# Gated two-branch attention, cross-attention and squared-ReLU MLP layer

A Trainium2 kernel in raw Bass, and a series of changes to it. Each change is traced through the code, then its result is given.

Weight chunks stream by DMA into six `raw` slots; ACT rounds each into `w_hi`, a ring of four, and DVE subtracts to leave the remainder in `w_lo`, which lies over `raw`. The tensor engine sums three products of high and low parts in PSUM and raises `w_used` in chunk order. Two gated attention branches, an attention over `mem` and an MLP follow one another, and the MLP runs its steps partly in `Fori` loops of `PER` steps. The MLP forms sums of weight and activation blocks (`t_sum`, `forms`), which ACT and DVE split again into `t_hi`, `t_lo`, `f_hi` and `f_lo` with two slots each. Many buffers share SBUF bytes through `over=`, and counted semaphores order the engines.

## The inputs

The reference program's inputs, by name, type and shape:

~~~text
x: float32 [1, 256, 1024]
mem: float32 [1, 256, 1024]
g_mix: float32 [1, 1024]
w_in: float32 [1, 1024, 5120]
w_br_moba: float32 [1, 512, 1024]
w_br_sb: float32 [1, 512, 1024]
w_out: float32 [1, 1024, 1024]
g_cross: float32 [1, 1024]
g_mem: float32 [1, 1024]
w_xq: float32 [1, 1024, 512]
w_xkv: float32 [1, 1024, 1024]
w_xo: float32 [1, 512, 1024]
g_mlp: float32 [1, 1024]
w_up: float32 [1, 1024, 4096]
w_down: float32 [1, 4096, 1024]
g_final: float32 [1024]
~~~

## The kernel

This version passes the check below. Parts that the changes do not touch are left out, as marked.

~~~python
import concourse.bass as bass
from concourse import mybir
from contextlib import ExitStack
P = 128
def weight_chunks(width, xw, d, ff):
    qkv, at = 3 * width, {}
    cols = [("w_in", 0, 8, base + 256 * j, 256) for base in (0, qkv) for j in range(4)]
    cols += [("w_in", 4 * j, 4, base, 512) for base in (2 * width, qkv + 2 * width) for j in range(2)]
    at["gate"] = len(cols)
    cols += [("w_in", 0, 8, 2 * qkv + 256 * j, 256) for j in range(2 * d // 256)]
    mem_k = [("w_xkv", 0, 8, 256 * j, 256) for j in range(2)]
    mem_v = [("w_xkv", 4 * j, 4, xw, 512) for j in range(2)]
    at["mem_k0"] = len(cols)
    cols += [mem_k[0]]
    at["branch"] = len(cols)
    cols += [(w, 0, 4, 512 * n, 512) for n in range(2) for w in ("w_br_moba", "w_br_sb")]
    at["out"] = len(cols)
    cols += [("w_out", 2 * j, 2, 0, 1024) for j in range(4)]
    at["mem_k1"], at["mem_v0"], at["xq"], at["mem_v1"] = (len(cols) + j for j in (0, 1, 2, 4))
    cols += [mem_k[1], mem_v[0]] + [("w_xq", 0, 8, 256 * j, 256) for j in range(2)] + [mem_v[1]]
    at["xo"] = len(cols)
    cols += [("w_xo", 2 * j, 2, 0, 1024) for j in range(2)]
# ... lines 23 to 31 left out
def hybrid_layer(nc, x, xT, mem, memT, gains, g_final, weights, ff, out):
    fp32, f32r = mybir.dt.float32, mybir.dt.float32r
    ACT, ALU = mybir.ActivationFunctionType, mybir.AluOpType
    AX = mybir.AxisListType.X
    SEQ, D = x.shape[1], x.shape[2]
    TOK = SEQ // P
    KT = D // P
    HEADS, DH = 8, 64
    WIDTH = HEADS * DH
    XH, XDH = 4, 128
    XW = XH * XDH
    RING, RAW = 4, 6
    CH = 2048
    PAIRS = ff // (2 * P)
    EPS, NEG = 1e-6, -1e30
# ... lines 47 to 49 left out
    MK = [at_chunk["mem_k0"], at_chunk["mem_k1"]]
    MV = [at_chunk["mem_v0"], at_chunk["mem_v1"]]
    LAST = len(chunks) - 1
    BODY = 12
    PER = BODY // 2
    ITERS = (PAIRS - 4) // PER
# ... lines 56 to 58 left out
    def up_chunk(u):
        return UP0 + max(2 * u - 1, 0)
    def down_chunk(u):
        return min(UP0 + 2 * u + 2, LAST)
# ... lines 63 to 66 left out
    H = 512
    X_PIECES = [(0, 1), (1, 2), (2, 4), (4, 6), (6, 8)]
    PIECES = [(0, *p) for p in X_PIECES] + [(1, k, k + 2) for k in range(0, 8, 2)] + [(2, 0, 4), (2, 4, 8)]
    def piece_no(i):
        return sum(k1 < KT for _, _, k1 in PIECES[:i + 1])
    ctx = ExitStack()
    with ctx:
        at = [(nc.sbuf_base + 31) // 32 * 32]
        def place(name, shape, dt=fp32, over=None):
            size = 4
            for s in shape[1:]:
                size *= s
            offset = at[0] if over is None else over
            t = nc.alloc_sbuf_tensor_at(name, shape, dt, offset=offset)
            if over is None:
                at[0] += (size + 31) // 32 * 32
            return t, offset
        def sb(name, shape, dt=fp32, over=None):
            return place(name, shape, dt, over)[0]
        def sem(name):
            return ctx.enter_context(nc.semaphore(name))
        raw, o = place("raw", [P, RAW, CH])
        w_lo = sb("w_lo", [P, RAW, CH], f32r, over=o)
        w_hi = sb("w_hi", [P, RING, CH], f32r)
        res = sb("res", [P, TOK, D])
        hT_hi = sb("hT_hi", [P, KT, SEQ], f32r)
        hT_lo = sb("hT_lo", [P, KT, SEQ], f32r)
        mT_hi, o = place("mT_hi", [P, KT, SEQ], f32r)
        t_hi = sb("t_hi", [P, 2, 4 * 512], f32r, over=o)
        mT_lo = sb("mT_lo", [P, KT, SEQ], f32r)
        qkT, o = place("qkT", [P, 16, SEQ])
        zeros = sb("zeros", [P, P], over=o)
        xT_raw = sb("xT_raw", [P, KT, SEQ], over=o + 8192)
        mixT_hi = sb("mixT_hi", [P, KT, SEQ], f32r, over=o)
        mixT_lo = sb("mixT_lo", [P, KT, SEQ], f32r, over=o + 8192)
        xqT = sb("xqT", [P, XH, SEQ], over=o)
        t_sum = sb("t_sum", [P, 2, 4 * 512], over=o)
        t_lo = sb("t_lo", [P, 2, 4 * 512], f32r, over=o)
        v_tok, o = place("v_tok", [P, TOK, 2 * WIDTH])
        mkT = sb("mkT", [P, XH, SEQ], over=o)
        mv_tok = sb("mv_tok", [P, TOK, XW], over=o + 4096)
        gfin = sb("gfin", [P, D], over=o)
        gateT, o = place("gateT", [P, 16, SEQ])
        xs = sb("xs", [P, TOK, D], over=o)
        memT_raw = sb("memT_raw", [P, KT, SEQ], over=o)
        mem_tok = sb("mem_tok", [P, TOK, D], over=o + 8192)
        aT_hi, o = place("aT_hi", [P, 8, SEQ], f32r)
        f_hi = sb("f_hi", [P, 2, 8 * P], f32r, over=o)
        aT_lo, o = place("aT_lo", [P, 8, SEQ], f32r)
        f_lo = sb("f_lo", [P, 2, 8 * P], f32r, over=o)
        alibi, o = place("alibi", [P, HEADS, SEQ])
        mo_u = sb("mo_u", [P, 2, 384])
        mo_pT = sb("mo_pT", [P, 2, 384])
        sb_aT = sb("sb_aT", [P, 2, 384])
        sb_t, o_t = place("sb_t", [P, 2, 384])
        sp_hi = sb("sp_hi", [P, 2, 384], f32r, over=o_t)
        sb_sp, o_sp = place("sb_sp", [P, 2, 384])
        sp_lo = sb("sp_lo", [P, 2, 384], f32r, over=o_sp)
        gated_a = sb("gated_a", [P, 2, 512], over=o)
        gated_b = sb("gated_b", [P, 2, 512], over=o + 4096)
# ... lines 127 to 129 left out
        p1_copy = sb("p1_copy", [P, 512], over=o + 2048)
        forms = sb("forms", [P, 8 * P], over=o + 4096)
        scratch = sb("scratch", [P, 4, 512], over=o + 8192)
        v_form = sb("v_form", [P, 512], over=o + 16384)
        w_form = sb("w_form", [P, 512], over=o + 18432)
        ident = sb("ident", [P, P])
        neg_ones_r = sb("neg_ones_r", [P, P], f32r)
        neg_ones = neg_ones_r[:, :].bitcast(fp32)
        ident_r = sb("ident_r", [P, P], f32r)
        neg_tri_r = sb("neg_tri_r", [P, P], f32r)
        future_r = sb("future_r", [P, 2, P], f32r)
        gT = sb("gT", [P, 32])
        rstd_diag = sb("rstd_diag", [P, SEQ])
        rstd_row = sb("rstd_row", [P, 2, SEQ])
        mem_row = sb("mem_row", [P, 2, SEQ])
        half = sb("half", [P, 2])
        neg_rstd = sb("neg_rstd", [P, 2])
        stat = sb("stat", [P, 5, 2])
        var = sb("var", [P, 5, 2])
        rstd = sb("rstd", [P, 5, 2])
        mo_max = sb("mo_max", [P, 4])
        mo_nmax = sb("mo_nmax", [P, 4])
        mo_sum = sb("mo_sum", [P, 4])
        mo_rsum = sb("mo_rsum", [P, 4])
# ... lines 154 to 158 left out
        x_rsum = sb("x_rsum", [P, XH, 2])
        assert at[0] <= nc.sbuf_usable_end
        X, MEM, X1, X2, X3 = range(5)
        G_MIX, G_CROSS, G_MEM, G_MLP = range(0, 32, 8)
        banks = ctx.enter_context(nc.psum_tensor("bank", [P, 8, 512], fp32))
        bank = [banks[:, i, :] for i in range(8)]
        MO_S, MO_PT, SB_Z, ATT_O = (2, 3), (6, 3), (4, 5), 7
        WARM_UP = 8
        V_BANKS, MV_BANKS, X_S, X_PT = ((0, 1), (6, 7)), (5, 2), (0, 1, 3, 6), (7, 4, 3, 6)
        X_ROW_BANK, MEM_ROW_BANK = 7, 1
        P3, P4, P5, P2, P1, P6, P7 = 1, 2, 3, 5, 4, 6, 7
        X3_BANKS = (P4, P5, P2, P3)
        def UP_BANK(u):
            return 1 if u == 1 else 0
# ... lines 173 to 186 left out
        NAMES = {X: "x", MEM: "mem", X1: "x1", X2: "x2"}
# ... lines 188 to 212 left out
        def _(sp):
            def load(c, slot, used=None):
                if used is not None:
                    sp.wait_ge(w_used, used)
                sp.dma_start(raw[:, slot, :], weights[bass.ds(c, 1), :, :].rearrange("c p n -> (c p) n"))\
                    .then_inc(raw_in[slot], 16)
            def load_piece(i):
                c, k0, k1 = PIECES[i]
                cols = slice(k0 * 256, k1 * 256)
                sp.dma_start(raw[:, c, cols], weights[c, :, cols]).then_inc(raw_in[c] if k1 == KT else piece_in[i], 16)
            for q, (k0, k1) in enumerate(X_PIECES):
                sp.dma_start(xT_raw[:, k0:k1, :], xT[:, k0:k1, :]).then_inc(xT_in[q], 16)
# ... lines 225 to 242 left out
            sp.wait_ge(x_av, XH)
            sp.dma_start(gfin[:, :], g_final.rearrange("(a d) -> a d", a=1).to_broadcast([P, D])).then_inc(gfin_in, 16)
            for t in range(TOK):
                sp.wait_ge(fin, t + 1)
# ... lines 247 to 251 left out
        def _(pool):
            steps = [0]
            def step(ins):
                steps[0] += 1
                ins.then_inc(pool_step, 1)
                pool.wait_ge(pool_step, steps[0])
# ... lines 258 to 261 left out
            def rsqrt(n, t0=0, t1=TOK):
                step(nc.gpsimd.tensor_scalar(var[:, n, t0:t1], stat[:, n, t0:t1], 1.0 / D, EPS, ALU.mult, ALU.add))
                nc.gpsimd.tensor_tensor(rstd[:, n, t0:t1], var[:, n, t0:t1], half[:, t0:t1], ALU.pow)\
                    .then_inc(rstd_ready, 1)
# ... lines 266 to 296 left out
        T_AT = {X1: [(b, m) for b in (0, 1, 6, 7) for m in range(2)],
                X2: [(0, 0), (1, 0), (7, 0), (4, 0), (2, 0), (2, 1), (3, 0), (3, 1)]}
        def t_tile(n, k):
            b, m = T_AT[n][k]
            return bank[b][:, SEQ * m:SEQ * m + SEQ]
        def bank_full(n, k):
            return 1 + max(j for j in range(KT) if T_AT[n][j][0] == T_AT[n][k][0])
        def flat(t):
            return t.rearrange("p b t -> p (b t)")
        @block.scalar
        def _(act):
# ... lines 308 to 310 left out
            def split_hi(slot, rslot, arrived, used):
                act.wait_ge(raw_in[rslot], arrived)
                if used is not None:
                    act.wait_ge(w_used, used)
                copy(w_hi[:, slot, :], raw[:, rslot, :], ACT.Copy).then_inc(w_hi_ready, 1)
            def split(c):
                split_hi(c % RING, c % RAW, 16 * (c // RAW + 1), c - RING + 1 if c >= RING else None)
            def high_T(n, k, dst, g):
                act.wait_ge(transposed[n], bank_full(n, k))
                copy(dst[:, k, :], t_tile(n, k), ACT.Copy, scale=gT[:, g + k:g + k + 1]).then_inc(hi_done[n], 1)
            def high_in(n, k, dst, whole, g):
                copy(dst[:, k, :], whole[:, k, :], ACT.Copy, scale=gT[:, g + k:g + k + 1])\
                    .then_inc(hi_done[n], 1)
            def split_piece(i):
                c, k0, k1 = PIECES[i]
                cols = slice(k0 * 256, k1 * 256)
                act.wait_ge(raw_in[c] if k1 == KT else piece_in[i], 16)
                copy(w_hi[:, c, cols], raw[:, c, cols], ACT.Copy)\
                    .then_inc(w_hi_ready if k1 == KT else piece_hi, 1)
            act.wait_ge(gains_in, 16)
            for q, (k0, k1) in enumerate(X_PIECES):
# ... lines 332 to 343 left out
            def v_out(b):
                act.wait_ge(w_used, 10 + 2 * b)
                for t in range(TOK):
                    copy(v_tok[:, t, b * WIDTH:(b + 1) * WIDTH], bank[V_BANKS[b][t]][:, :], ACT.Copy,
                         scale=rstd[:, X, t:t + 1]).then_inc(v_evac, 1)
            def att_high(p):
                act.wait_ge(sb_av, p + 1)
                copy(aT_hi[:, p:p + 5:4, :], bank[ATT_O].rearrange("p (b q) -> p b q", b=2), ACT.Copy)\
                    .then_inc(att_hi, 1)
            def softplus_exp(p):
# ... lines 354 to 368 left out
                act.wait_ge(sb_raw, p + 1)
                copy(sp_hi[:, :, :], sb_sp[:, :, :], ACT.Copy).then_inc(sp_hi_done, 1)
            act.wait_ge(memT_in, 16)
            split(12)
# ... lines 373 to 381 left out
            for p in range(HEADS // 2):
# ... lines 383 to 390 left out
                split(GATE0 + 2 * p + 5)
            act.wait_ge(gate_evac, 8)
            for n in range(2):
                for b in range(2):
# ... lines 395 to 398 left out
            for j in range(4):
                act.wait_ge(mixed, j + 1)
                copy(flat(mixT_hi[:, 2 * j:2 * j + 2, :]), gated_a[:, j % 2, :], ACT.Copy).then_inc(mix_hi, 1)
                if j == 1:
                    split(25)
# ... lines 404 to 414 left out
            for j in range(2):
                act.wait_ge(w_used, XQ0 + j + 1)
                copy(flat(xqT[:, 2 * j:2 * j + 2, :]), bank[(7, 4)[j]][:, :], ACT.Copy).then_inc(xq_evac, 1)
                if j == 0:
                    split(34)
# ... lines 420 to 425 left out
                last.then_inc(x_exp, 1)
            act.wait_ge(w_used, MV[1] + 1)
            act.wait_ge(rstd_ready, 2)
            for t in range(TOK):
                copy(mv_tok[:, t, :], bank[MV_BANKS[t]][:, :], ACT.Copy, scale=rstd[:, MEM, t:t + 1])\
                    .then_inc(mv_evac, 1)
            split(35)
            for p in range(2):
                act.wait_ge(x_av, 2 * p + 2)
                copy(flat(aT_hi[:, 2 * p:2 * p + 2, :]), bank[p][:, :], ACT.Copy).then_inc(xo_hi, 1)
            def arrived(c, i):
                act.wait_ge(raw_in[c % RAW], 16 * (BODY // RAW) * i + 16 * (c // RAW + 1))
            def high_up(u, i=0):
                c = up_chunk(u)
                arrived(c, i)
                act.wait_ge(w_used, BODY * i + (c - RING + 1))
                copy(w_hi[:, c % RING, :], raw[:, c % RAW, :], ACT.Copy).then_inc(up_hi, 1)
            def high_down(u, i=0, cols=3 * H):
                c = down_chunk(u)
                arrived(c, i)
                act.wait_ge(w_used, BODY * i + (c - RING + 1))
                copy(w_hi[:, c % RING, 0:cols], raw[:, c % RAW, 0:cols], ACT.Copy).then_inc(down_hi, 1)
            def high_t13(u, i=0):
                act.wait_ge(t_made, 3 * PER * i + (3 * u + 1))
                if u >= 2:
                    act.wait_ge(w_used, BODY * i + (down_chunk(u - 2) + 1))
                copy(t_hi[:, u % 2, 0:2 * H], t_sum[:, u % 2, 0:2 * H], ACT.Copy).then_inc(t13_hi, 1)
            def high_t24(u, i=0):
                act.wait_ge(t_made, 3 * PER * i + (3 * u + 3))
                copy(t_hi[:, u % 2, 2 * H:4 * H], t_sum[:, u % 2, 2 * H:4 * H], ACT.Copy).then_inc(t24_hi, 1)
            def square_relu(u, i=0):
                act.wait_ge(w_used, BODY * i + (up_chunk(u) + 1))
                copy(relu[:, :], bank[UP_BANK(u)][:, :], ACT.Relu).then_inc(u_relu, 1)
                if u >= 1:
                    act.wait_ge(f_lo_done, PER * i + u)
                act.wait_ge(u_relu, PER * i + (u + 1))
                copy(forms[:, 0:4 * P], relu[:, :], ACT.Square).then_inc(u_sq, 1)
            def high_forms(u, i=0, made=3, upto=8):
                act.wait_ge(s_made, 3 * PER * i + (3 * u + made))
                copy(f_hi[:, u % 2, 0:upto * P], forms[:, 0:upto * P], ACT.Copy).then_inc(f_hi_done, 1)
            def mlp_step(u, i=0):
                high_forms(u - 1, i)
                high_t13(u, i)
                high_down(u, i)
                square_relu(u, i)
                high_t24(u, i)
                high_up(u + 2, i)
            high_up(0)
            high_up(1)
            high_down(0)
            for k in range(KT):
                high_T(X2, k, hT_hi, G_MLP)
            high_t13(0)
            high_t24(0)
            square_relu(0)
            high_up(2)
            mlp_step(1)
            act.wait_ge(x2_ready, TOK)
            for t in range(TOK):
                copy(xs[:, t, :], res[:, t, :], ACT.Square, accum_out=stat[:, X2, t:t + 1]).then_inc(x2_sumsq, 1)
            with act.Fori(0, ITERS) as i:
                for u in range(2, 2 + PER):
                    mlp_step(u, i)
            u = PAIRS - 2
            high_forms(u - 1)
            high_t13(u)
            high_down(u)
            square_relu(u)
            high_t24(u)
            high_down(u + 1, cols=4 * H)
            high_forms(u)
            square_relu(u + 1)
            high_forms(u + 1, made=1, upto=6)
            act.wait_ge(p_done, 1)
            copy(p1_copy[:, :], bank[P1][:, :], ACT.Copy).then_inc(p1_out, 1)
            for t in range(TOK):
                for c in range(2):
# ... lines 503 to 506 left out
            act.wait_ge(rstd_ready, 5)
            copy(xs[:, 1, D // 2:D], xs[:, 1, D // 2:D], ACT.Copy, scale=rstd[:, X3, 1:2]).then_inc(fin_act, 1)
        @block.vector
        def _(dve):
            steps = [0]
            def step(ins):
                steps[0] += 1
                ins.then_inc(dve_step, 1)
                dve.wait_ge(dve_step, steps[0])
            sub = ALU.subtract
            def low(dst, whole, high):
                return nc.vector.tensor_tensor(dst, whole, high.bitcast(fp32), sub)
            def split_lo(slot, rslot, hi):
                dve.wait_ge(w_hi_ready, hi)
                low(w_lo[:, rslot, :], raw[:, rslot, :], w_hi[:, slot, :]).then_inc(w_lo_ready, 1)
            def split(c):
                split_lo(c % RING, c % RAW, c + 1)
            def low_T(n, k, hi, lo, g):
                dve.wait_ge(hi_done[n], bank_full(n, k))
                nc.vector.scalar_tensor_tensor(lo[:, k, :], t_tile(n, k), gT[:, g + k:g + k + 1],
                                               hi[:, k, :].bitcast(fp32), ALU.mult, sub).then_inc(lo_done[n], 1)
            def sum_squares(scratch, src, n, t):
                return nc.vector.tensor_tensor_reduce(out=scratch, in0=src, in1=src, scale=1.0, scalar=0.0,
                                                      op0=ALU.mult, op1=ALU.add, accum_out=stat[:, n, t:t + 1])
            def low_in(n, k, hi, lo, whole, g):
                dve.wait_ge(hi_done[n], k + 1)
                nc.vector.scalar_tensor_tensor(lo[:, k, :], whole[:, k, :], gT[:, g + k:g + k + 1],
                                               hi[:, k, :].bitcast(fp32), ALU.mult, sub).then_inc(lo_done[n], 1)
            def split_piece(i):
                c, k0, k1 = PIECES[i]
                cols = slice(k0 * 256, k1 * 256)
                dve.wait_ge(*((w_hi_ready, c + 1) if k1 == KT else (piece_hi, piece_no(i))))
                low(w_lo[:, c, cols], raw[:, c, cols], w_hi[:, c, cols])\
                    .then_inc(w_lo_ready if k1 == KT else piece_lo, 1)
            def diagonal(n, rows):
                dve.wait_ge(rstd_ready, rows)
                for t in range(TOK):
                    last = nc.vector.tensor_scalar(rstd_diag[:, t * P:(t + 1) * P], ident[:, :], rstd[:, n, t:t + 1],
                                                   -1.0, ALU.mult, ALU.mult)
                last.then_inc(diag_ready, 1)
            def spread(dst, b, rows):
                dve.wait_ge(row_done, rows)
                for j in range(2):
                    last = nc.vector.tensor_copy(dst[:, j, :], bank[b][:, 0:SEQ])
                last.then_inc(row_ready, 1)
            nc.vector.memset(zeros[:, :], 0.0).then_inc(zeros_ready, 1)
            dve.wait_ge(gains_in, 16)
            for q, (k0, k1) in enumerate(X_PIECES):
                for k in range(k0, k1):
                    low_in(X, k, hT_hi, hT_lo, xT_raw, G_MIX)
                split_piece(q)
            for i in range(len(X_PIECES), len(PIECES)):
                split_piece(i)
            split(3)
            dve.wait_ge(x_in[1], 16)
            sum_squares(xs[:, 1, :], res[:, 1, :], X, 1).then_inc(sumsq_dve, 1)
            dve.wait_ge(ident_ready, 1)
            diagonal(X, 1)
            split(4)
            spread(rstd_row, X_ROW_BANK, 1)
            dve.wait_ge(row_ready, 1)
            for c in range(8):
                dve.wait_ge(w_used, c + 1)
                nc.vector.scalar_tensor_tensor(flat(qkT[:, 2 * c:2 * c + 2, :]), bank[c][:, :],
                                               DH ** -0.5 if c % 4 < 2 else 1.0, flat(rstd_row[:, :, :]),
                                               ALU.mult, ALU.mult).then_inc(qk_evac, 1)
                split(c + 5)
            dve.wait_ge(mem_in, 16)
            for t in range(TOK):
                last = sum_squares(mem_tok[:, t, :], mem_tok[:, t, :], MEM, t)
            last.then_inc(sumsq_dve, 1)
            def att_low(p):
                dve.wait_ge(att_hi, p + 1)
                low(aT_lo[:, p:p + 5:4, :], bank[ATT_O].rearrange("p (b q) -> p b q", b=2), aT_hi[:, p:p + 5:4, :])\
                    .then_inc(att_lo, 1)
            def scores(p):
# ... lines 583 to 591 left out
                step(last)
                nc.vector.tensor_scalar(mo_nmax[:, :], mo_max[:, :], -1.0, None, ALU.mult).then_inc(mo_biased, 1)
                dve.wait_ge(sb_ln, p + 1)
                nc.vector.scalar_tensor_tensor(sb_sp[:, :, :], banks[:, SB_Z[0]:SB_Z[1] + 1, 0:384], 0.0, sb_t[:, :, :],
# ... lines 596 to 608 left out
            split(13)
            for k in range(KT):
                low_in(MEM, k, mT_hi, mT_lo, memT_raw, G_MEM)
                if k == KT // 2:
                    split(14)
            split(15)
            spread(mem_row, MEM_ROW_BANK, 2)
            def gate_out(h):
                dve.wait_ge(w_used, GATE0 + h + 1)
                nc.vector.tensor_tensor(flat(gateT[:, 2 * h:2 * h + 2, :]), bank[h % 2][:, :],
                                        flat(rstd_row[:, :, :]), ALU.mult).then_inc(gate_evac, 1)
            dve.wait_ge(lo_done[MEM], KT)
            for p in range(HEADS // 2):
                gate_out(2 * p)
                dve.wait_ge(mo_t, p + 1)
                if p:
                    dve.wait_ge(sb_av, p)
                for i in range(2):
                    last = nc.vector.tensor_copy(mo_pT[:, i, :], bank[MO_PT[i]][:, 0:384])
                last.then_inc(mo_pt, 1)
                split(GATE0 + 2 * p + 4)
                if p + 1 < HEADS // 2:
                    scores(p + 1)
                gate_out(2 * p + 1)
                att_low(p)
                split(GATE0 + 2 * p + 5)
            split(24)
            def mem_k_out(i, b):
                dve.wait_ge(row_ready, 2)
                dve.wait_ge(w_used, MK[i] + 1)
                nc.vector.tensor_tensor(flat(mkT[:, 2 * i:2 * i + 2, :]), bank[b][:, :], flat(mem_row[:, :, :]),
                                        ALU.mult).then_inc(mk_evac, 1)
            mem_k_out(0, 3)
            for j in range(4):
                n, jj = j // 2, j % 2
                dve.wait_ge(w_used, BR0 + 2 * n + 1)
                dve.wait_ge(sig_ready, 2 * n + 1)
                if j >= 2:
                    dve.wait_ge(mix_hi, j - 1)
                nc.vector.tensor_tensor(gated_a[:, jj, :], bank[4 * n + jj][:, :], flat(gateT[:, 2 * j:2 * j + 2, :]),
                                        ALU.mult)
                dve.wait_ge(w_used, BR0 + 2 * n + 2)
                dve.wait_ge(sig_ready, 2 * n + 2)
                step(nc.vector.tensor_tensor(gated_b[:, jj, :], bank[4 * n + 2 + jj][:, :],
                                             flat(gateT[:, 8 + 2 * j:10 + 2 * j, :]), ALU.mult))
                nc.vector.tensor_tensor(gated_a[:, jj, :], gated_a[:, jj, :], gated_b[:, jj, :], ALU.add)\
                    .then_inc(mixed, 1)
# ... lines 656 to 663 left out
            def wait_tile(t, c, n, used):
                i = 2 * t + c
                dve.wait_ge(*((tile_done, 3 * n + i + 1) if i < 3 else (w_used, used)))
            def add_residual(n, used, banks, done):
                for t in range(TOK):
                    for c in range(2):
                        wait_tile(t, c, n, used)
                        s = res[:, t, 512 * c:512 * c + 512]
                        last = nc.vector.tensor_tensor(s, bank[banks[2 * t + c]][:, :], s, ALU.add)
                    last.then_inc(done, 1)
# ... lines 674 to 686 left out
            for h in range(XH):
# ... lines 688 to 690 left out
                nc.vector.scalar_tensor_tensor(x_bias[:, h, :], x_max[:, h, :], -1.0, x_scale[:, :], ALU.mult,
                                               ALU.mult).then_inc(x_biased, 1)
                if h == 1:
                    split(34)
# ... lines 695 to 704 left out
            for p in range(2):
                dve.wait_ge(xo_hi, p + 1)
                low(flat(aT_lo[:, 2 * p:2 * p + 2, :]), bank[p][:, :], flat(aT_hi[:, 2 * p:2 * p + 2, :]))\
                    .then_inc(xo_lo, 1)
            split(35)
            def low_up(u, i=0):
                c = up_chunk(u)
                dve.wait_ge(up_hi, PER * i + (u + 1))
                low(w_lo[:, c % RAW, :], raw[:, c % RAW, :], w_hi[:, c % RING, :]).then_inc(up_lo, 1)
            def low_down(u, a, b, made, i=0):
                c = down_chunk(u)
                dve.wait_ge(down_hi, PER * i + (u + 1))
                dve.wait_ge(t_made, 3 * PER * i + made)
                cols = slice(H * a, H * b)
                low(w_lo[:, c % RAW, cols], raw[:, c % RAW, cols], w_hi[:, c % RING, cols]).then_inc(down_lo, 1)
            def blocks(t, n):
                return t.rearrange("p (b n) -> p b n", n=n)
            def sum_t13(u, i=0):
                c = down_chunk(u)
                dve.wait_ge(raw_in[c % RAW], 16 * (BODY // RAW) * i + 16 * (c // RAW + 1))
                if u >= 2:
                    dve.wait_ge(w_used, BODY * i + (down_chunk(u - 2) + 1))
                b = raw[:, c % RAW, :]
                b12 = b[:, H * B12:H * B12 + H].rearrange("p (a n) -> p a n", a=1).to_broadcast([P, 2, H])
                nc.vector.tensor_tensor(blocks(t_sum[:, u % 2, 0:2 * H], H), blocks(b[:, 0:2 * H], H), b12, ALU.add)\
                    .then_inc(t_made, 1)
            def sum_t(u, t, b, t_in, made, i=0):
                c = down_chunk(u)
                dve.wait_ge(t_made, 3 * PER * i + made)
                nc.vector.tensor_tensor(t_sum[:, u % 2, H * t:H * t + H], raw[:, c % RAW, H * b:H * b + H],
                                        t_sum[:, u % 2, H * t_in:H * t_in + H], ALU.add).then_inc(t_made, 1)
            def sum_t2(u, i=0):
                sum_t(u, T2, B22, T1, 3 * u + 1, i)
            def sum_t4(u, i=0):
                sum_t(u, T4, B21, T2, 3 * u + 2, i)
            def low_t13(u, i=0):
                dve.wait_ge(t13_hi, PER * i + (u + 1))
                dve.wait_ge(t_made, 3 * PER * i + (3 * u + 2))
                low(t_lo[:, u % 2, 0:2 * H], t_sum[:, u % 2, 0:2 * H], t_hi[:, u % 2, 0:2 * H]).then_inc(t_lo_done, 1)
            def low_t24(u, i=0):
                dve.wait_ge(t24_hi, PER * i + (u + 1))
                dve.wait_ge(t_made, 3 * PER * i + (3 * u + 3))
                low(t_lo[:, u % 2, 2 * H:4 * H], t_sum[:, u % 2, 2 * H:4 * H], t_hi[:, u % 2, 2 * H:4 * H])\
                    .then_inc(t_lo_done, 1)
            def form(n, of):
                return forms[:, n * P:n * P + of * P]
            def form_s31(u, i=0):
                dve.wait_ge(u_sq, PER * i + (u + 1))
                a21 = form(A21, 1).rearrange("p (a n) -> p a n", a=1).to_broadcast([P, 2, P])
                nc.vector.tensor_tensor(blocks(form(S3, 2), P), a21, blocks(form(A11, 2), P), sub).then_inc(s_made, 1)
            def form_s2(u, i=0):
                dve.wait_ge(s_made, 3 * PER * i + (3 * u + 1))
                nc.vector.tensor_tensor(form(S2, 1), form(A11, 1), form(S1, 1), sub).then_inc(s_made, 1)
            def form_s4(u, i=0):
                dve.wait_ge(s_made, 3 * PER * i + (3 * u + 2))
                nc.vector.tensor_tensor(form(S4, 1), form(A12, 1), form(S2, 1), sub).then_inc(s_made, 1)
            def low_forms(u, i=0, upto=8):
                dve.wait_ge(f_hi_done, PER * i + (u + 1))
                low(f_lo[:, u % 2, 0:upto * P], forms[:, 0:upto * P], f_hi[:, u % 2, 0:upto * P])\
                    .then_inc(f_lo_done, 1)
            def mlp_step(u, i=0):
                sum_t13(u, i)
                low_forms(u - 1, i)
                sum_t2(u, i)
                low_up(u + 1, i)
                sum_t4(u, i)
                low_down(u, B11, B22 + 1, 3 * u + 2, i)
                low_t13(u, i)
                form_s31(u, i)
                low_down(u, B21, B21 + 1, 3 * u + 3, i)
                form_s2(u, i)
                low_t24(u, i)
                form_s4(u, i)
            low_up(0)
            low_up(1)
            add_residual(1, XO0 + 2, (2, 3, 5, 6), x2_ready)
            for k in range(KT):
                low_T(X2, k, hT_hi, hT_lo, G_MLP)
            sum_t13(0)
            sum_t2(0)
            sum_t4(0)
            low_down(0, B11, B22 + 1, 2)
            low_t13(0)
            form_s31(0)
            low_down(0, B21, B21 + 1, 3)
            form_s2(0)
            low_t24(0)
            form_s4(0)
            mlp_step(1)
            with dve.Fori(0, ITERS) as i:
                for u in range(2, 2 + PER):
                    mlp_step(u, i)
            dve.wait_ge(x2_sumsq, TOK)
            step(nc.vector.tensor_scalar(var[:, X2, :], stat[:, X2, :], 1.0 / D, EPS, ALU.mult, ALU.add))
            step(nc.vector.reciprocal(rstd[:, X2, :], var[:, X2, :]))
            step(nc.vector.tensor_scalar(neg_rstd[:, :], rstd[:, X2, :], -1.0, None, ALU.mult))
            u = PAIRS - 2
            mlp_step(u)
            low_forms(u)
            u = PAIRS - 1
            low_down(u, 0, 4, 3 * u)
            dve.wait_ge(u_sq, u + 1)
            a = blocks(forms[:, :], P)
            nc.vector.tensor_tensor(a[:, D1:D2 + 1, :], a[:, A11:A12 + 1:2, :], a[:, A21:A22 + 1:2, :], sub)                .then_inc(s_made, 1)
            low_forms(u, upto=6)
            def add_p(t, c, src, scale):
                s = res[:, t, 512 * c:512 * c + 512]
                return nc.vector.scalar_tensor_tensor(s, src, scale[:, t:t + 1], s, ALU.mult, ALU.add)
            r2, n2 = rstd[:, X2, :], neg_rstd[:, :]
            dve.wait_ge(p1_out, 1)
            dve.wait_ge(p_done, 3)
            nc.vector.tensor_tensor(v_form[:, :], p1_copy[:, :], bank[P6][:, :], sub).then_inc(v_made, 1)
            add_p(1, 0, p1_copy[:, :], r2)
            dve.wait_ge(v_made, 1)
            nc.vector.tensor_tensor(w_form[:, :], v_form[:, :], bank[P7][:, :], sub).then_inc(v_made, 1)
            add_p(1, 1, v_form[:, :], n2).then_inc(v_made, 1)
            dve.wait_ge(v_made, 2)
            add_p(0, 0, w_form[:, :], r2)
            step(add_p(0, 1, w_form[:, :], n2))
            def x3(t, c):
                wait_tile(t, c, 2, LAST + 1)
                add_p(t, c, bank[X3_BANKS[2 * t + c]][:, :], r2).then_inc(x3_ready, 1)
                if (t, c) == (0, 1):
                    step(add_p(1, 1, bank[P5][:, :], r2))
            def gain(t, c):
                s = slice(512 * c, 512 * c + 512)
                dve.wait_ge(x3_ready, TOK * t + c + 1)
                nc.vector.tensor_tensor(xs[:, t, s], res[:, t, s], gfin[:, s], ALU.mult).then_inc(gained, 1)
            def normed(t, cols):
                dve.wait_ge(gained, 2 * t + 2)
                dve.wait_ge(rstd_ready, 4 + t)
                nc.vector.tensor_scalar(xs[:, t, cols], xs[:, t, cols], rstd[:, X3, t:t + 1], None, ALU.mult)\
                    .then_inc(fin, 1)
            dve.wait_ge(gfin_in, 16)
            for t in range(TOK):
                for c in range(2):
# ... lines 841 to 846 left out
        def _(pe):
            mm, tr = nc.tensor.matmul, nc.tensor.transpose
            def weights_T(c, xh, xl, k0, nk, outs, used, kt_wait=None, between=None):
# ... lines 850 to 855 left out
                for k, m in order:
# ... lines 857 to 861 left out
                    wh, wl = w_hi[:, c % RING, at_:at_ + P], w_lo[:, c % RAW, at_:at_ + P]
                    first = k == 0 and (m == 0 or not kt_wait)
                    for n, (w, v) in enumerate(((wh, xh), (wh, xl), (wl, xh))):
                        last = mm(outs[m], w, v[:, k0 + k, :], start=first and n == 0, stop=k == nk - 1 and n == 2,
# ... lines 866 to 884 left out
            def halves(b):
                return [bank[b][:, 0:SEQ], bank[b][:, SEQ:2 * SEQ]]
            def transpose_stream(n, src, ready):
                for t in range(TOK):
                    pe.wait_ge(ready, t + 1)
                    for k in range(KT):
                        last = tr(t_tile(n, k)[:, t * P:(t + 1) * P], src[:, t, k * P:(k + 1) * P], ident[:, :])
                        if t == TOK - 1:
                            last.then_inc(transposed[n], 1)
# ... lines 894 to 896 left out
            def pieces_of(c):
                def wait(k):
                    if c == 0:
                        pe.wait_ge(lo_done[X], k + 1)
                    for i, (chunk, k0, k1) in enumerate(PIECES):
                        if (chunk, k0) == (c, k):
                            pe.wait_ge(*((w_lo_ready, c + 1) if k1 == KT else (piece_lo, piece_no(i))))
                return wait
            def spread_rstd(b, n):
                pe.wait_ge(masks_ready, 1)
                pe.wait_ge(diag_ready, n)
                mm(bank[b][:, 0:SEQ], neg_ones, rstd_diag[:, :], start=True, stop=True).then_inc(row_done, 1)
            for c in range(8):
                if c == X_ROW_BANK:
                    pe.wait_ge(row_ready, 1)
                weights_T(c, hT_hi, hT_lo, 0, KT, halves(c), c + 1 if c > 2 else None,
                          pieces_of(c) if c <= 2 else None,
# ... lines 914 to 948 left out
            def gate(h, m):
                c = GATE0 + h
                for kk in range(KT):
                    a = kk * 256 + m * P
                    wh, wl = w_hi[:, c % RING, a:a + P], w_lo[:, c % RAW, a:a + P]
                    for n, (w, v) in enumerate(((wh, hT_hi), (wh, hT_lo), (wl, hT_hi))):
                        last = mm(halves(h % 2)[m], w, v[:, kk, :], start=kk == 0 and n == 0,
                                  stop=kk == KT - 1 and n == 2)
                return last
            def attended(p):
                o = bank[ATT_O]
                for b, a_ in enumerate((mo_pT, sb_aT)):
                    if b == 1:
                        pe.wait_ge(sb_exp, p + 1)
                    for kt, (qa, qb, ka, kb) in enumerate(((0, 256, 0, 256), (128, 256, 256, 384))):
                        for i in range(2):
                            v0 = b * WIDTH + DH * (2 * p + i)
                            last = mm(o[DH * i:DH * i + DH, SEQ * b + qa:SEQ * b + qb], v_tok[:, kt, v0:v0 + DH],
                                      a_[:, i, ka:kb], start=b == 0 and kt == 0, stop=kt == 1, skip_group_check=True)
                last.then_inc(sb_av, 1)
            for p in range(HEADS // 2):
# ... lines 970 to 972 left out
                else:
                    pe.wait_ge(gate_evac, 2 * p - 1)
                pe.wait_ge(w_lo_ready, GATE0 + 2 * p + 1)
                gate(2 * p, 0)
# ... lines 977 to 993 left out
                t.then_inc(mo_t, 1)
                pe.wait_ge(*((gate_evac, 2 * p) if p else (row_ready, 2)))
                pe.wait_ge(w_lo_ready, GATE0 + 2 * p + 2)
                gate(2 * p + 1, 0)
# ... lines 998 to 1005 left out
            weights_T(MK[0], mT_hi, mT_lo, 0, KT, halves(3), MK[0] + 1)
            pe.wait_ge(gate_evac, 8)
            pe.wait_ge(att_lo, 4)
            for n in range(2):
# ... lines 1010 to 1031 left out
            def cross_scores(p):
                pe.wait_ge(xq_evac, p + 1)
                for h in (2 * p, 2 * p + 1):
                    for t in range(TOK):
                        last = mm(bank[X_S[h]][:, SEQ * t:SEQ * t + SEQ], xqT[:, h, t * P:(t + 1) * P], mkT[:, h, :],
                                  start=True, stop=True)
                    last.then_inc(x_s, 1)
# ... lines 1039 to 1062 left out
            def up(u, i=0, kt_wait=None):
                pe.wait_ge(up_lo, PER * i + (u + 1))
                if u >= 2:
                    pe.wait_ge(u_relu, PER * i + u)
                weights_T(up_chunk(u), hT_hi, hT_lo, 0, KT, halves(UP_BANK(u)), None, kt_wait)
# ... lines 1068 to 1086 left out
            def down_plain(u):
# ... lines 1088 to 1091 left out
                for p, pairs in ((P4, ((A21, B11), (A22, B21))), (P5, ((A21, B12), (A22, B22))),
                                 (P2, ((A11, B11), (A12, B21))), (P3, ((D1, B12), (D2, B22)))):
                    for k, (a, n) in enumerate(pairs):
                        sh, sl = f_hi[:, b, a * P:a * P + P], f_lo[:, b, a * P:a * P + P]
                        for j, (s, w) in enumerate(((sh, wh), (sh, wl), (sl, wh))):
                            last = mm(bank[p], s, w[:, n * H:n * H + H], start=False, stop=(k, j) == (1, 2),
                                      skip_group_check=True)
                    last.then_inc(w_used if p == P3 else tile_done, 1)
            up(0, kt_wait=lambda k: pe.wait_ge(lo_done[X2], k + 1))
            up(1)
# ... lines 1102 to 1110 left out
def kernel(**inputs):
# ... lines 1112 to 1114 left out
    def transposed(a):
        return a[0].T.reshape(-1, P, a.shape[1]).transpose(1, 0, 2)
# ... lines 1117 to 1128 left out
    for name, a in laid_out.items():
        a = np.ascontiguousarray(a)
        arrays[f"in_{name}_dram"] = a
        args.append(nc.dram_tensor(f"in_{name}_dram", a.shape, mybir.dt.from_np(a.dtype), kind="ExternalInput").ap())
    shape = inputs["x"].shape
    out = nc.dram_tensor("out_dram", shape, mybir.dt.float32, kind="ExternalOutput").ap()
# ... lines 1135 to 1137 left out
~~~

## The check

Each version is built for the chip and then run in the instruction-level simulator with its race detector on. The run must end, and the outputs must be finite and agree with the reference within bounds. A version can fail by a data race (a PSUM bank conflict among them), a semaphore race, a deadlock, NaN or inf, wrong values, a read of memory that it has not written, or a refusal by the build. The simulator fills memory that was never written with NaN and refuses most reads of bytes that still belong to an earlier tile.

## Change 1, to the kernel above

~~~diff
--- before.py
+++ after.py
@@ -786,10 +786,11 @@
             low_down(0, B11, B22 + 1, 2)
             low_t13(0)
             form_s31(0)
+            form_s2(0)
+            form_s4(0)
             low_down(0, B21, B21 + 1, 3)
-            form_s2(0)
             low_t24(0)
-            form_s4(0)
+            low_forms(0)
             mlp_step(1)
             with dve.Fori(0, ITERS) as i:
                 for u in range(2, 2 + PER):
@@ -800,13 +801,14 @@
             step(nc.vector.tensor_scalar(neg_rstd[:, :], rstd[:, X2, :], -1.0, None, ALU.mult))
             u = PAIRS - 2
             mlp_step(u)
+            low_down(u + 1, 0, 2, 3 * u + 3)
             low_forms(u)
             u = PAIRS - 1
-            low_down(u, 0, 4, 3 * u)
+            low_down(u, 2, 4, 3 * u)
+            dve.wait_ge(gfin_in, 16)
             dve.wait_ge(u_sq, u + 1)
             a = blocks(forms[:, :], P)
             nc.vector.tensor_tensor(a[:, D1:D2 + 1, :], a[:, A11:A12 + 1:2, :], a[:, A21:A22 + 1:2, :], sub)                .then_inc(s_made, 1)
-            low_forms(u, upto=6)
             def add_p(t, c, src, scale):
                 s = res[:, t, 512 * c:512 * c + 512]
                 return nc.vector.scalar_tensor_tensor(s, src, scale[:, t:t + 1], s, ALU.mult, ALU.add)
@@ -815,12 +817,14 @@
             dve.wait_ge(p_done, 3)
             nc.vector.tensor_tensor(v_form[:, :], p1_copy[:, :], bank[P6][:, :], sub).then_inc(v_made, 1)
             add_p(1, 0, p1_copy[:, :], r2)
+            low_forms(u, upto=6)
             dve.wait_ge(v_made, 1)
             nc.vector.tensor_tensor(w_form[:, :], v_form[:, :], bank[P7][:, :], sub).then_inc(v_made, 1)
             add_p(1, 1, v_form[:, :], n2).then_inc(v_made, 1)
             dve.wait_ge(v_made, 2)
             add_p(0, 0, w_form[:, :], r2)
-            step(add_p(0, 1, w_form[:, :], n2))
+            add_p(0, 1, w_form[:, :], n2).then_inc(v_made, 1)
+            dve.wait_ge(v_made, 4)
             def x3(t, c):
                 wait_tile(t, c, 2, LAST + 1)
                 add_p(t, c, bank[X3_BANKS[2 * t + c]][:, :], r2).then_inc(x3_ready, 1)
~~~

The change reorders the vector engine's first MLP step, adding a `low_forms(0)` call before `mlp_step(1)`, and in the tail splits the last `low_down`, delays `low_forms(u, upto=6)` and counts on `v_made`. Two things are to be checked: whether `f_lo_done` rises once per step, after the last read of `forms` for that step, and whether `down_plain` reads `w_lo` only after both `low_down` halves.

ACT's `square_relu` overwrites `forms[:, 0:4 * P]` behind `act.wait_ge(f_lo_done, PER * i + u)`, so step `u` relies on one increment from each of `low_forms(0)` to `low_forms(u - 1)`. The new line issues `low_forms(0)`. `mlp_step(1)` then issues `low_forms(u - 1, i)`, which is `low_forms(0)` again.

Both write `f_lo[:, 0, 0:1024]` behind the same wait, `f_hi_done` at 1. Between them stands only `sum_t13(1)`, which waits for `raw_in` alone because `u` is below 2. The `f_hi_done` wait leads back through ACT's wait for `s_made` at 3 to `form_s4(0)`, which was issued before the first of the two writes. No wait covers that first write, so the second one races it on `f_lo`.

The count is a second fault: it runs one ahead, so `square_relu(2)` no longer waits for `low_forms(1)`. ACT gets there only after all of its step 1, so the double write is met first. The two `low_down` halves, columns 0 to 2H and 2H to 4H, are issued after the loop, later still.

Verdict: it fails with a data race.

Result: the version failed with a data race.

~~~text
RaceCondition: Single-core race (core 0)
WRITE(f_lo_77) without proper synchronization with prior op WRITE(f_lo_77) which is DVE instruction #253, but this WRITE is only synchronized with DVE instructions through #250.
Prior Instruction I-1454 : DVE TensorTensor wait:S[f_hi_done]>=1 out=[dt.float32r@f_lo_77_set:[[2048, 128], [1, 1024]]] in=[dt.float32@forms_92_set:[[1024, 128], [1, 1024]], dt.float32@f_hi_75_set:[[2048, 128], [1, 1024]]] op=AluOpType.subtract  update:S[f_lo_done]++1
Current Instruction I-1458 : DVE TensorTensor wait:S[f_hi_done]>=1 out=[dt.float32r@f_lo_77_set:[[2048, 128], [1, 1024]]] in=[dt.float32@forms_92_set:[[1024, 128], [1, 1024]], dt.float32@f_hi_75_set:[[2048, 128], [1, 1024]]] op=AluOpType.subtract  update:S[f_lo_done]++1
~~~

## Change 2, to the kernel above

~~~diff
--- before.py
+++ after.py
@@ -83,6 +83,8 @@
             return t, offset
         def sb(name, shape, dt=fp32, over=None):
             return place(name, shape, dt, over)[0]
+        def skip_to(place_in_512):
+            at[0] += (place_in_512 - at[0]) % 512
         def sem(name):
             return ctx.enter_context(nc.semaphore(name))
         raw, o = place("raw", [P, RAW, CH])
@@ -97,8 +99,9 @@
         qkT, o = place("qkT", [P, 16, SEQ])
         zeros = sb("zeros", [P, P], over=o)
         xT_raw = sb("xT_raw", [P, KT, SEQ], over=o + 8192)
-        mixT_hi = sb("mixT_hi", [P, KT, SEQ], f32r, over=o)
-        mixT_lo = sb("mixT_lo", [P, KT, SEQ], f32r, over=o + 8192)
+        mixT_hi = sb("mixT_hi", [P, KT, SEQ], f32r, over=o + 384)
+        mixT_lo = sb("mixT_lo", [P, KT, SEQ], f32r, over=o + 8192 + 448)
+        at[0] += 512
         xqT = sb("xqT", [P, XH, SEQ], over=o)
         t_sum = sb("t_sum", [P, 2, 4 * 512], over=o)
         t_lo = sb("t_lo", [P, 2, 4 * 512], f32r, over=o)
@@ -110,10 +113,13 @@
         xs = sb("xs", [P, TOK, D], over=o)
         memT_raw = sb("memT_raw", [P, KT, SEQ], over=o)
         mem_tok = sb("mem_tok", [P, TOK, D], over=o + 8192)
+        skip_to(192)
         aT_hi, o = place("aT_hi", [P, 8, SEQ], f32r)
         f_hi = sb("f_hi", [P, 2, 8 * P], f32r, over=o)
+        skip_to(320)
         aT_lo, o = place("aT_lo", [P, 8, SEQ], f32r)
         f_lo = sb("f_lo", [P, 2, 8 * P], f32r, over=o)
+        skip_to(128)
         alibi, o = place("alibi", [P, HEADS, SEQ])
         mo_u = sb("mo_u", [P, 2, 384])
         mo_pT = sb("mo_pT", [P, 2, 384])
@@ -140,8 +146,8 @@
         future_r = sb("future_r", [P, 2, P], f32r)
         gT = sb("gT", [P, 32])
         rstd_diag = sb("rstd_diag", [P, SEQ])
-        rstd_row = sb("rstd_row", [P, 2, SEQ])
-        mem_row = sb("mem_row", [P, 2, SEQ])
+        rstd_row = sb("rstd_row", [P, SEQ])
+        mem_row = sb("mem_row", [P, SEQ])
         half = sb("half", [P, 2])
         neg_rstd = sb("neg_rstd", [P, 2])
         stat = sb("stat", [P, 5, 2])
@@ -546,9 +552,11 @@
                 last.then_inc(diag_ready, 1)
             def spread(dst, b, rows):
                 dve.wait_ge(row_done, rows)
-                for j in range(2):
-                    last = nc.vector.tensor_copy(dst[:, j, :], bank[b][:, 0:SEQ])
-                last.then_inc(row_ready, 1)
+                nc.vector.tensor_copy(dst[:, :], bank[b][:, 0:SEQ]).then_inc(row_ready, 1)
+            def halves_of(t):
+                return t.rearrange("p (a n) -> p a n", a=2)
+            def twice(row):
+                return row.rearrange("p (a n) -> p a n", a=1).to_broadcast([P, 2, SEQ])
             nc.vector.memset(zeros[:, :], 0.0).then_inc(zeros_ready, 1)
             dve.wait_ge(gains_in, 16)
             for q, (k0, k1) in enumerate(X_PIECES):
@@ -567,8 +575,8 @@
             dve.wait_ge(row_ready, 1)
             for c in range(8):
                 dve.wait_ge(w_used, c + 1)
-                nc.vector.scalar_tensor_tensor(flat(qkT[:, 2 * c:2 * c + 2, :]), bank[c][:, :],
-                                               DH ** -0.5 if c % 4 < 2 else 1.0, flat(rstd_row[:, :, :]),
+                nc.vector.scalar_tensor_tensor(qkT[:, 2 * c:2 * c + 2, :], halves_of(bank[c][:, :]),
+                                               DH ** -0.5 if c % 4 < 2 else 1.0, twice(rstd_row[:, :]),
                                                ALU.mult, ALU.mult).then_inc(qk_evac, 1)
                 split(c + 5)
             dve.wait_ge(mem_in, 16)
@@ -615,8 +623,8 @@
             spread(mem_row, MEM_ROW_BANK, 2)
             def gate_out(h):
                 dve.wait_ge(w_used, GATE0 + h + 1)
-                nc.vector.tensor_tensor(flat(gateT[:, 2 * h:2 * h + 2, :]), bank[h % 2][:, :],
-                                        flat(rstd_row[:, :, :]), ALU.mult).then_inc(gate_evac, 1)
+                nc.vector.tensor_tensor(gateT[:, 2 * h:2 * h + 2, :], halves_of(bank[h % 2][:, :]),
+                                        twice(rstd_row[:, :]), ALU.mult).then_inc(gate_evac, 1)
             dve.wait_ge(lo_done[MEM], KT)
             for p in range(HEADS // 2):
                 gate_out(2 * p)
@@ -636,7 +644,7 @@
             def mem_k_out(i, b):
                 dve.wait_ge(row_ready, 2)
                 dve.wait_ge(w_used, MK[i] + 1)
-                nc.vector.tensor_tensor(flat(mkT[:, 2 * i:2 * i + 2, :]), bank[b][:, :], flat(mem_row[:, :, :]),
+                nc.vector.tensor_tensor(mkT[:, 2 * i:2 * i + 2, :], halves_of(bank[b][:, :]), twice(mem_row[:, :]),
                                         ALU.mult).then_inc(mk_evac, 1)
             mem_k_out(0, 3)
             for j in range(4):
~~~

The change shifts `mixT_hi` and `mixT_lo`, pads the starts of `aT_hi`, `aT_lo` and `alibi`, and stores `rstd_row` and `mem_row` once, broadcasting them to both halves when read. Two things are to be checked: whether the shifted `mixT_hi` and `mixT_lo` overlap no bytes still in use, `v_tok` included, and whether every reader of the single rows multiplies each `SEQ` half by the full row.

`qkT` takes 16 * 256 * 4 = 16384 bytes from `o`. `mixT_hi`, 8192 bytes, lies at 384 to 8576 and `mixT_lo` at 8640 to 16832. `at[0] += 512` puts `v_tok` at 16896, so neither reaches it or the other. ACT writes `mixT_hi` behind `mixed`, which DVE raises after `att_low(3)`. That waits for `att_hi` at 4, which ACT raises behind `sb_av` at 4, the last `attended`, fed by the last scores; `qkT` is dead by then. `xqT` is written behind `w_used` at `XQ0 + 1`, past the `w_out` chunks. The padding adds at most 480 + 448 + 512 = 1440 bytes, and the two shorter rows free 2048.

`spread` copies `bank[b][:, 0:SEQ]` into the row and raises `row_ready` once per call, the count its readers wait for. `twice` gives [P, 2, SEQ] with the row repeated, and `halves_of` splits 512 bank columns into two of 256. In the `qkT` product, `gate_out` and `mem_k_out`, element (a, n) therefore meets row element n, the token of column n in either half.

Verdict: it passes the check.

Result: the version passed the check.

## Change 3, on top of change 2

~~~diff
--- before.py
+++ after.py
@@ -91,11 +91,17 @@
         w_lo = sb("w_lo", [P, RAW, CH], f32r, over=o)
         w_hi = sb("w_hi", [P, RING, CH], f32r)
         res = sb("res", [P, TOK, D])
+        skip_to(256)
         hT_hi = sb("hT_hi", [P, KT, SEQ], f32r)
+        skip_to(320)
         hT_lo = sb("hT_lo", [P, KT, SEQ], f32r)
-        mT_hi, o = place("mT_hi", [P, KT, SEQ], f32r)
+        o = at[0]
+        skip_to(384)
+        mT_hi = sb("mT_hi", [P, KT, SEQ], f32r)
+        skip_to(416)
+        mT_lo = sb("mT_lo", [P, KT, SEQ], f32r)
         t_hi = sb("t_hi", [P, 2, 4 * 512], f32r, over=o)
-        mT_lo = sb("mT_lo", [P, KT, SEQ], f32r)
+        skip_to(128)
         qkT, o = place("qkT", [P, 16, SEQ])
         zeros = sb("zeros", [P, P], over=o)
         xT_raw = sb("xT_raw", [P, KT, SEQ], over=o + 8192)
~~~

The change pads the starts of `hT_hi`, `hT_lo`, `mT_hi`, `mT_lo` and `qkT` to chosen offsets modulo 512, and places `t_hi` at the address held before `mT_hi` is padded. Two things are to be checked: whether `t_hi` lies wholly between the end of `hT_lo` and the start of `qkT`, and whether the padded layout still ends within `nc.sbuf_usable_end`.

`hT_lo` is 8192 bytes, a multiple of 32, so `o = at[0]` is exactly its end, at 320 modulo 512. `skip_to(384)` adds 64 bytes and `mT_hi` takes `o` + 64 to `o` + 8256. `skip_to(416)` adds 32 and `mT_lo` takes `o` + 8288 to `o` + 16480. `skip_to(128)` adds 224, so `qkT` starts at `o` + 16704. `t_hi` is 2 * 2048 * 4 = 16384 bytes from `o` and stays between the two. ACT first writes it behind `t_made` at 1, which `sum_t13(0)` raises after `add_residual` waited for `w_used` at `XO0 + 2`, past every memory chunk that reads `mT_hi` and `mT_lo`.

`raw`, `w_hi` and `res` are multiples of 512 bytes and `at[0]` starts at a multiple of 32, so `skip_to(256)` adds at most 480. The pads up to `qkT` then add 64 + 64 + 32 + 224 = 384. The later ones add 512, 64, 128 and 320. The total is at most 1888 bytes, against 2048 that the single `rstd_row` and `mem_row` free, so the layout ends below the kernel above, inside `nc.sbuf_usable_end`.

Verdict: it passes the check.

Result: the version passed the check.

## Change 4, to the kernel above

~~~diff
--- before.py
+++ after.py
@@ -432,7 +432,8 @@
             split(35)
             for p in range(2):
                 act.wait_ge(x_av, 2 * p + 2)
-                copy(flat(aT_hi[:, 2 * p:2 * p + 2, :]), bank[p][:, :], ACT.Copy).then_inc(xo_hi, 1)
+                copy(aT_hi[:, 2 * p:2 * p + 2, :], bank[p].rearrange("p (b q) -> p b q", b=2), ACT.Copy)\
+                    .then_inc(xo_hi, 1)
             def arrived(c, i):
                 act.wait_ge(raw_in[c % RAW], 16 * (BODY // RAW) * i + 16 * (c // RAW + 1))
             def high_up(u, i=0):
@@ -462,9 +463,11 @@
                 copy(forms[:, 0:4 * P], relu[:, :], ACT.Square).then_inc(u_sq, 1)
             def high_forms(u, i=0, made=3, upto=8):
                 act.wait_ge(s_made, 3 * PER * i + (3 * u + made))
-                copy(f_hi[:, u % 2, 0:upto * P], forms[:, 0:upto * P], ACT.Copy).then_inc(f_hi_done, 1)
+                first = P if upto == 8 else 0
+                copy(f_hi[:, u % 2, first:upto * P], forms[:, first:upto * P], ACT.Copy).then_inc(f_hi_done, 1)
             def mlp_step(u, i=0):
-                high_forms(u - 1, i)
+                if u > 1:
+                    high_forms(u - 1, i)
                 high_t13(u, i)
                 high_down(u, i)
                 square_relu(u, i)
@@ -478,6 +481,7 @@
             high_t13(0)
             high_t24(0)
             square_relu(0)
+            high_forms(0)
             high_up(2)
             mlp_step(1)
             act.wait_ge(x2_ready, TOK)
~~~

The change writes the `aT_hi` copy with three-dimensional patterns, makes eight-form `high_forms` calls skip the first block, and moves `high_forms(0)` ahead of `high_up(2)`. Two things are to be checked: whether every `f_hi` block that `low_forms` and the matmuls read has been written as `f_hi`, the first included, and whether `s_made` reaches 3 without needing anything ACT issues after `high_forms(0)`.

`high_forms(0)` runs with `upto=8`, so `first` is `P` and ACT writes `f_hi[:, 0, 128:1024]`. `low_forms(0)` still takes `f_hi[:, u % 2, 0:upto * P]`, columns 0 to 1023. `f_hi` is placed with `over=o` on `aT_hi`, so its first 512 bytes are the first 128 columns of `aT_hi[:, 0, :]`, written by ACT's cross-attention copy for `p` = 0. Once `f_hi_done` is 1, DVE reads those bytes as `f_hi` while they still belong to `aT_hi`, and the simulator refuses the read. Without that refusal, block 0 of `f_lo` would be formed from attention values.

`s_made` reaches 3 through `form_s31(0)`, `form_s2(0)` and `form_s4(0)`. Up to there DVE needs `down_hi`, `t13_hi`, `u_sq` and `t24_hi` at 1, all raised by ACT calls in front of `high_forms(0)`, so the moved call completes. `if u > 1` keeps one `f_hi_done` per step, and the three-dimensional `aT_hi` copy covers the same bytes. Nothing stops DVE short of the bad read.

Verdict: it reads memory that it has not written, or goes out of bounds.

Result: the version read memory that it had not written, or went out of bounds.

~~~text
RuntimeError: Attempt to read data for sbuf tensor f_hi_75 (id: 32) accessed memory that's potentially conflicting with
  - aT_hi_74 (line 80, 
~~~
